# A change to a kernel

A Trainium2 kernel in raw Bass. Each change is traced through the code before it is run; then its result is given, and at the end why.

## The inputs

From the reference program:

~~~python
D_MODEL = 1024
BATCH = 1
SEQ = 256
DEPTH = 2
CTX_LEN = 256
GRID_W = 64
NORM_EPS = 1e-6
ROPE_THETA = 10000.0
GDN_HEADS = 8
GDN_DK = 64
GDN_DV = 64
GDN_CHUNK = 64
CONV_K = 5
SWA_Q_HEADS = 8
SWA_KV_HEADS = 2
SWA_HEAD_DIM = 64
SWA_WINDOW = 128
SWA_BLOCK = 128
MLA_HEADS = 8
MLA_Q_RANK = 384
MLA_KV_RANK = 256
MLA_NOPE = 64
MLA_ROPE = 32
MLA_V = 64
DIFF_HEADS = 4
DIFF_HEAD_DIM = 64
Q_BLOCK = 128
D_FF = 2816
N_EXPERTS = 8
TOP_K = 2
D_FF_EXPERT = 3584
N_EVEN = (DEPTH + 1) // 2
N_ODD = DEPTH // 2
GDN_QKV = GDN_HEADS * (2 * GDN_DK + GDN_DV)
GDN_Z = GDN_HEADS * GDN_DV
SWA_Q = SWA_Q_HEADS * SWA_HEAD_DIM
SWA_KV = SWA_KV_HEADS * SWA_HEAD_DIM
EVEN_COLS = (GDN_QKV, GDN_Z, 2 * GDN_HEADS, 2 * GDN_HEADS, SWA_Q, SWA_KV, SWA_KV)
EVEN_IN = sum(EVEN_COLS)
EVEN_MIX = GDN_Z + SWA_Q
DIFF_QK = DIFF_HEADS * 2 * DIFF_HEAD_DIM
DIFF_VW = DIFF_HEADS * 2 * DIFF_HEAD_DIM
ODD_COLS = (MLA_Q_RANK, MLA_KV_RANK, MLA_ROPE, DIFF_QK, DIFF_QK, DIFF_VW)
~~~

The reference program's inputs, by name, type and shape:

~~~text
x: float32 [1, 256, 1024]
c: float32 [1, 1024]
ctx: float32 [1, 256, 1024]
c_ctx: float32 [1024]
e_mod_w: float32 [1, 1024, 6144]
e_mod_b: float32 [1, 6144]
e_norms: float32 [1, 4, 1024]
e_w_in: float32 [1, 1024, 2848]
e_conv_w: float32 [1, 5, 1536]
e_a_log: float32 [1, 2, 8]
e_dt_bias: float32 [1, 2, 8]
e_gdn_norm: float32 [1, 64]
e_sink: float32 [1, 8]
e_w_out: float32 [1, 1024, 1024]
e_ffn_gate: float32 [1, 1024, 2816]
e_ffn_up: float32 [1, 1024, 2816]
e_ffn_down: float32 [1, 2816, 1024]
o_mod_w: float32 [1, 1024, 6144]
o_mod_b: float32 [1, 6144]
o_norms: float32 [1, 4, 1024]
o_w_in: float32 [1, 1024, 2208]
o_q_norm: float32 [1, 384]
o_kv_norm: float32 [1, 256]
o_w_uq: float32 [1, 384, 768]
o_w_ukv: float32 [1, 256, 1024]
o_lambda: float32 [1, 4, 64]
o_subln: float32 [1, 128]
o_w_out: float32 [1, 1024, 1024]
o_router: float32 [1, 1024, 8]
o_exp_gate: float32 [1, 8, 1024, 3584]
o_exp_up: float32 [1, 8, 1024, 3584]
o_exp_down: float32 [1, 8, 3584, 1024]
~~~

## The kernel

This version passes the check below. Parts that the changes do not touch are left out, as marked.

~~~python
from contextlib import ExitStack
import numpy as np
import concourse.bass as bass
from concourse import mybir
F32 = mybir.dt.float32
F32R = mybir.dt.float32r
I32 = mybir.dt.int32
ALU = mybir.AluOpType
ACT = mybir.ActivationFunctionType
AXX = mybir.AxisListType.X
P = 128
D = 1024
KB = D // P
TILES = 4
LAT = 2
# ... lines 16 to 18 left out
HD = 64
CH = 64
F_DENSE = 2816
F_EXP = 3584
EXPERTS = 8
# ... lines 24 to 75 left out
    c["earlier"] = np.tile((e[None, :] < e[:, None]).reshape(1, 64), (P, 1))
    return np.concatenate([np.asarray(c[n], np.float32).reshape(P, -1) for n, _ in CONST_PARTS], 1)
def shared_semaphores():
# ... lines 79 to 85 left out
    kind("turned", *((t + "_tr", 2 * n) for t, n in turns))
    for e in ("_evA", "_evD"):
        kind("turned" + e, *((t + e, n) for t, n in turns))
# ... lines 89 to 106 left out
class Tally:
    def __init__(self, sem):
        self.sem, self.n = sem, 0
    def add(self, ins, k=1):
        ins.then_inc(self.sem, k)
        self.n += k
def hybrid_trunk(nc, a, out):
    ctx = ExitStack()
    with ctx:
# ... lines 116 to 118 left out
        def S(name):
            name = SHARED.get(name, (name, 0))[0]
            if name not in sems:
                sems[name] = ctx.enter_context(nc.semaphore(name))
            return sems[name]
        def nth(name, n):
            return S(name), SHARED.get(name, (name, 0))[1] + n
# ... lines 126 to 133 left out
        ps = ctx.enter_context(nc.psum_tensor("ps", [P, 8, 512], F32))
# ... lines 135 to 159 left out
        modc = sb("modc", [P, 48, 2])
        modn = sb("modn", [P, 48, 2])
        mrow = sb("mrow", [2, 2, 512])
        scaleA = sb("scaleA", [P, KB, 2])
# ... lines 164 to 173 left out
        def place(slots=range(RING)):
# ... lines 175 to 178 left out
            slot_of.append(min(slots, key=lambda n: last[n]))
        def take(parts, freed_by, count, borrowed=None):
            stream.append((parts, freed_by, count, borrowed))
# ... lines 182 to 199 left out
        for n in range(11):
            i = len(stream)
            place()
            e_gu.append(take([(sv(i, 8, 256), kview(a["e_ffn_gate"][0], 256 * n, 256 * n + 256)),
# ... lines 204 to 207 left out
        for half in range(2):
            for n, (k0, k1) in enumerate(DOWN):
                i = len(stream)
                place()
                e_down.append(take([(sv(i, k1 - k0, 512), a["e_ffn_down"][0][k0 * P:k1 * P, :].rearrange(
# ... lines 213 to 217 left out
        for n, (c0, c1) in enumerate(O_CH):
            made += 2 if O_LAT[n] else 4
            o_in.append(simple(ow, c0, c1, "orow_made", made))
# ... lines 221 to 225 left out
        for i, (parts, *_r) in enumerate(stream):
            per_slot[slot_of[i]] += 16 * len(parts)
            landed_at.append(per_slot[slot_of[i]])
# ... lines 229 to 235 left out
        def phase_over(eng, name):
            eng.drain().then_inc(S("phase_over"), 1)
            phase_ended(eng, name)
        FCH = 512
        NCHUNK = F_EXP // FCH
        MO = BZ + 1024
        xn_l = M(MO, 2, D)
        fT = M(MO + 2048, KB, 256)
        xsT, xsH_r, xsL_r = M(MO + 4096, KB, P), R(MO + 2048, KB, P), R(MO + 4096, KB, P)
        xsH = xsH_r.bitcast(F32)
        hrow = M(MO + 5120, 2, FCH)
        hTH_r, hTL_r = R(MO + 6144, 2, 4, P), R(MO + 3072, 2, 4, P)
        hTH = hTH_r.bitcast(F32)
        ysb = M(MO + 7168, D)
        moe = M(MO + 8192, 2, D)
        pick = M(MO + 10240, 2, P)
        pickw = M(MO + 10496, 2, P)
        pickT = M(MO + 10752, 2, P)
        mtmp = M(MO + 11008, D)
        MRING, HRING, HALF = 7, 6, 2048
        wslot, wslot_r = ([at_(n * HALF, HALF) for n in range(MRING)] for at_ in (M, R))
        hslot_r = [R((MRING + n) * HALF, HALF) for n in range(HRING)]
        hslot = [h.bitcast(F32) for h in hslot_r]
        def parts_of(n, kind):
            k = 2 if kind == "d" else 4
            return tuple(b.rearrange("p (k n) -> p k n", k=k) for b in (hslot_r[n % HRING], wslot_r[n % MRING]))
        logit, rank = (sb(n, [P, 2, EXPERTS]) for n in ("logit", "rank"))
        sel16, gate16, posn16 = (sb(n, [P, 2, 2 * EXPERTS]) for n in ("sel", "gate", "posn"))
        sel, gate, posn = (b[:, :, 0:EXPERTS] for b in (sel16, gate16, posn16))
        pair = sb("pair", [P, 2, 64])
        router = sb("router", [P, KB, EXPERTS])
        ORDER = [(kind, 0, h) for kind in "gu" for h in range(2)]
        for c in range(1, NCHUNK):
            ORDER += [(kind, c, h) for kind in "gu" for h in range(2)] + [("d", c - 1, h) for h in range(2)]
        ORDER += [("d", NCHUNK - 1, h) for h in range(2)]
        UNITS = len(ORDER)
# ... lines 272 to 280 stand in the diff
        def passes(eng):
            eng.wait_ge(*nth("plan_ready", 1))
            return eng.value_load(plan_i[0:1, 15:16], min_val=EXPERTS, max_val=MAX_PASSES)
        def moe_sync(sp):
            wg, wu, wd = (a[n][0] for n in ("o_exp_gate", "o_exp_up", "o_exp_down"))
            wg, wu, wd = (w.rearrange("e d f -> (e d) f") for w in (wg, wu, wd))
            def weights(it, e):
                for n, (kind, c, h) in enumerate(ORDER):
                    sp.wait_ge(*nth("moe_read", it * UNITS + (n + 1)))
                    dst = wslot[n % MRING]
                    if kind == "d":
                        src = wd[bass.ds(e * F_EXP + (c * FCH + h * 2 * P), 2 * P), :].rearrange("(k p) n -> p k n", p=P)
                        dst = dst.rearrange("p (k n) -> p k n", k=2)
                    else:
                        w = wg if kind == "g" else wu
                        src = w[bass.ds(e * D + h * 4 * P, 4 * P), c * FCH:c * FCH + FCH].rearrange("(k p) n -> p k n", p=P)
                        dst = dst.rearrange("p (k n) -> p k n", k=4)
                    sp.dma_start(dst, src).then_inc(S(f"mlanded{n % MRING}"), 16)
            weights(0, 0)
            n_passes = passes(sp)
            with sp.Fori(1, n_passes) as it:
                weights(it, sp.value_load(plan_i[0:1, bass.ds(it, 1)], min_val=0, max_val=EXPERTS - 1))
        @block.sync
        def _(sp):
            sp.dma_start(const[:], a["consts"]).then_inc(S("const_in"), 16)
            sp.dma_start(rows1[0:8, :], a["c"].rearrange("a (k p) -> (a k) p", p=P)).then_inc(S("small_in"), 16)
            sp.dma_start(rows1[8:16, :], a["c_ctx"].rearrange("(k p) -> k p", p=P)).then_inc(S("small_in"), 16)
            sp.dma_start(rows1[16:64, :], a["e_mod_b"].rearrange("a (k p) -> (a k) p", p=P)).then_inc(S("small_in"), 16)
            sp.dma_start(rows1[64:112, :], a["o_mod_b"].rearrange("a (k p) -> (a k) p", p=P)).then_inc(S("small_in"), 16)
            sp.dma_start(rows2[0:32, :], a["e_norms"].rearrange("a m (k p) -> (a m k) p", p=P)).then_inc(S("small_in"), 16)
            sp.dma_start(rows2[32:64, :], a["o_norms"].rearrange("a m (k p) -> (a m k) p", p=P)).then_inc(S("small_in"), 16)
            sp.dma_start(rows2[64:124, :], a["e_conv_w"].rearrange("a m (k p) -> (a m k) p", p=P)).then_inc(S("small_in"), 16)
            sp.dma_start(rows3[0:3, :], a["o_q_norm"].rearrange("a (k p) -> (a k) p", p=P)).then_inc(S("small_in"), 16)
# ... lines 314 to 389 left out
        for t in ALL:
            for h in range(HEADS):
                nk = 256 if t < LAT else 512
                g = h // 4
                sw_jobs.append(dict(q=swq[0:HD, h, t * P:t * P + P], k=swk[0:HD, g, 0:nk], nk=nk, vw=HD,
                                    v=[rowbuf[:, b, 1184 + g * HD:1184 + g * HD + HD] for b in range(nk // P)],
                                    scale=HD ** -0.5, mask=band[:, t - LAT, :] if t >= LAT else None,
                                    sink=sink[:, h:h + 1], nsink=nsink[:, h:h + 1], out=qkvrow[:, t, 512 + h * HD:512 + h * HD + HD]))
        ml_jobs = []
        for t in range(2):
            for h in range(HEADS):
                ml_jobs.append(dict(q=qT1[0:96, h, t * P:t * P + P], k=kT1[0:96, h, :], nk=512, vw=HD,
                                    v=[rowkv[:, b, h * P + HD:h * P + P] for b in range(4)],
                                    scale=96 ** -0.5, mask=None, sink=None, out=cat1[:, t, h * HD:h * HD + HD]))
        rs = sb("rs", [P, 3, 64])
        @block.tensor
        def _(pe):
            def turn(bank, j, src, dst_p=P, cols=P):
                k = src.shape[0]
                return pe.transpose(ps[0:dst_p, bank, j * P:j * P + cols], src, ident[0:k, 0:k])
            def norm_T(tag, tiles, buf=tmp):
                for n in range(len(tiles)):
                    pe.wait_ge(*nth(tag + "_xn", n + 1))
                    for half in range(2):
                        if n >= 2:
                            pe.wait_ge(*nth(tag + ("_evA", "_evD")[half], n - 1))
                        for j in range(4):
                            ins = turn(2 * (n % 2) + half, j, buf[:, n % 2, (4 * half + j) * P:(4 * half + j + 1) * P])
                        ins.then_inc(S(tag + "_tr"), 1)
            def cat_T(tag, src, tiles):
                for n, t in enumerate(tiles):
                    for half in range(2):
                        if n >= 2:
                            pe.wait_ge(*nth(tag + ("_evA", "_evD")[half], n - 1))
                        for j in range(4):
                            ins = turn(2 * (n % 2) + half, j, src(t)[:, (4 * half + j) * P:(4 * half + j + 1) * P])
# ... lines 426 to 454 left out
            turn(0, 0, rows1[0:112, :], P, 112)
            turn(0, 1, rows2[0:124, :], P, 124)
            turn(0, 2, rows3[0:5, :], P, 5).then_inc(S("cols_tr"), 1)
# ... lines 458 to 469 left out
            def conv_turn(b):
# ... lines 471 to 473 left out
                for t in ALL:
                    ins = turn(4 + b % 2, t, sil_c[:, b % 2, t * P:t * P + P])
# ... lines 476 to 513 left out
            for seg in range(2):
# ... lines 515 to 525 left out
                for tl in range(2):
# ... lines 527 to 531 left out
                    for b in range(8):
# ... lines 533 to 538 left out
                        for j in range(4):
                            h = 4 * (b % 2) + j
                            if b < 4:
                                src = (k_, q_)[b // 2][:, h * HD:h * HD + HD]
                                ins = turn(b, j, src, HD)
                            else:
                                src = (kbgrow, qgrow)[(b - 4) // 2][:, h].rearrange("p d k -> p (d k)")
                                ins = turn(b, j, src)
# ... lines 547 to 549 left out
                    for kind in range(2):
                        for h in range(HEADS):
                            for c in range(2):
                                cs = slice(c * CH, c * CH + CH)
# ... lines 554 to 564 left out
                    for lv in range(6):
                        for d in range(2):
# ... lines 567 to 571 left out
                            for h in range(HEADS):
                                for c in range(2):
                                    cs, hs = slice(c * CH, c * CH + CH), slice(h * CH, h * CH + CH)
# ... lines 575 to 579 left out
                        for d in range(2):
# ... lines 581 to 583 left out
                            for which in range(2):
                                if which == 0 and lv == 5:
                                    continue
                                for h in range(HEADS):
                                    for c in range(2):
                                        cs, hs = slice(c * CH, c * CH + CH), slice(h * CH, h * CH + CH)
# ... lines 590 to 595 left out
                for n in range(4):
                    N = 4 * seg + n
                    where = []
                    for d in range(2):
                        s = n if d == 0 else 3 - n
                        where.append((s // 2, slice((s % 2) * CH, (s % 2) * CH + CH), slice(d * 64, d * 64 + 64)))
                    def each(bank, lhs, rhs, by_chunk_out):
                        for d in range(2):
                            tl, cs, ds_ = where[d]
                            for h in range(HEADS):
                                hs = slice(h * CH, h * CH + CH)
# ... lines 607 to 627 left out
            def attention(tag, jobs):
# ... lines 629 to 634 left out
                def turn_probs(n):
# ... lines 636 to 638 left out
                    for b in range(jobs[n]["nk"] // P):
                        ins = turn(2 + n % 2, b, prob[:, n % 2, b * P:b * P + P])
# ... lines 641 to 659 left out
            for h in range(10):
                if h >= 4:
                    pe.wait_ge(*nth("swtr_ev" + "AD"[h % 2], (h - 4) // 2 + 1))
                for t in ALL:
                    ins = turn(h % 4, t, rowbuf[:, t, 544 + h * HD:544 + h * HD + HD], HD)
# ... lines 665 to 724 left out
            for j in range(3):
                for t in range(2):
                    ins = turn(j, t, cq[:, t, j * P:j * P + P])
            ins.then_inc(S("lr_tr"), 1)
            for j in range(2):
                for t in ALL:
                    ins = turn(3 + j, t, ckvkr[:, t, j * P:j * P + P])
# ... lines 732 to 743 left out
            for h in range(16):
                if h >= 4:
                    pe.wait_ge(*nth("mtr_ev" + "AD"[h % 2], (h - 4) // 2 + 1))
                for t in (ALL if h < 8 else (0, 1)):
                    src = k96[:, t, h, :] if h < 8 else rowq[:, t, (h - 8) * 96:(h - 8) * 96 + 96]
                    ins = turn(h % 4, t, src, 96)
# ... lines 750 to 753 left out
            for h in range(16):
                if h >= 4:
                    pe.wait_ge(*nth("dtr_ev" + "AD"[h % 2], (h - 4) // 2 + 1))
                for t in (ALL if h < 8 else (0, 1)):
                    src = (dk[:, t] if h < 8 else dq[:, t])[:, (h % 8) * HD:(h % 8) * HD + HD]
                    ins = turn(h % 4, t, src, HD)
# ... lines 760 to 769 left out
            def dturn(n):
# ... lines 771 to 773 left out
                for b in range(4):
                    ins = turn(4 + n % 2, b, prob1[:, 2 * (n % 2), b * P:b * P + P])
# ... lines 776 to 781 left out
                if n + 2 < 8:
                    dscores(n + 2)
                if n + 1 < 8:
                    dturn(n + 1)
                pe.wait_ge(*nth("df_pt", n + 1))
                if n >= 2:
                    pe.wait_ge(*nth("df_o", n - 1))
                for b in range(4):
                    ins = pe.matmul(ps[:, 6 + n % 2, 0:P], probT1[:, n % 2, b * P:b * P + P], dv[:, b, h * P:h * P + P],
                                    start=(b == 0), stop=(b == 3))
                ins.then_inc(S("df_pv"), 1)
            phase_over(pe, "df")
            pe.wait_ge(*nth("subln", 1))
            cat_T("ooutc", lambda t: cat1[:, t - 2, :], LATS)
            pe.wait_ge(*nth("ooutc_evA", 2))
            pe.wait_ge(*nth("ooutc_evD", 2))
            gate_rows("o1", 1)
            phase_over(pe, "ocat")
            out_proj("oout", o_out, LATS, 2)
            pe.drain().then_inc(S("moe_read"), MRING)
            phase_over(pe, "omix")
            norm_T("on2", LATS, xn_l)
            pe.wait_ge(*nth("on2_evA", 2))
            pe.wait_ge(*nth("on2_evD", 2))
            for t in range(2):
                for k in range(KB):
                    ins = pe.matmul(ps[:, 4, t * 8:t * 8 + 8], fT[:, k, t * P:t * P + P], router[:, k, :],
                                    start=(k == 0), stop=(k == KB - 1))
            ins.then_inc(S("logits"), 1)
            pe.wait_ge(*nth("selected", 1))
            pe.matmul(ps[:, 5, 0:8], C("before"), sel[:, 0, :], start=True, stop=True)
            pe.matmul(ps[:, 5, 8:16], ones, sel[:, 0, :], start=True, stop=False)
            pe.matmul(ps[:, 5, 8:16], C("before"), sel[:, 1, :], start=False, stop=True)
# ... lines 815 to 838 stand in the diff
                def down(c):
                    for h in range(2):
                        split(UNIT_OF["d", c, h])
                        if h == 0:
                            pe.wait_ge(*nth("m_ht", it * NCHUNK + (c + 1)))
                        wh, wl = parts_of(UNIT_OF["d", c, h], "d")
                        for f in range(2):
                            first, last = c == 0 and h == 0 and f == 0, c == NCHUNK - 1 and h == 1 and f == 1
                            xh, xl = hTH_r[:, c % 2, 2 * h + f, :], hTL_r[:, c % 2, 2 * h + f, :]
                            for n, (x, w) in enumerate(((xh, wh), (xh, wl), (xl, wh))):
                                for o in range(2):
                                    ins = pe.matmul(ps[:, 4 + o, :], x, w[:, f, 512 * o:512 * o + 512],
                                                    start=first and n == 0, stop=last and n == 2)
                        ins.then_inc(S("moe_read"), 1)
                for c in range(NCHUNK):
                    for w in range(2):
                        if w == 1 and c >= 1:
                            hidden_turn(c - 1)
                        if c >= 2:
                            pe.wait_ge(*nth("m_h", it * NCHUNK + (c - 1)))
                        for h in range(2):
                            n = UNIT_OF["gu"[w], c, h]
                            split(n)
                            wh, wl = parts_of(n, "g")
                            for k in range(4):
                                xh, xl = xsH_r[:, 4 * h + k, :], xsL_r[:, 4 * h + k, :]
                                for m, (x, y) in enumerate(((xh, wh), (xh, wl), (xl, wh))):
# ... lines 866 to 881 stand in the diff
            def copy(dst, src):
                return act.activation(dst, src, ACT.Copy)
            def norm_T(tag, tiles, shift, dst):
                def square(n):
                    if n:
                        act.wait_ge(*nth(tag + "_ss", n))
                    act.activation(ps[:, 6:8, :], xr[:, tiles[n], :].rearrange("p (a b) -> p a b", a=2), ACT.Square,
                                   accum_out=st[:, n:n + 1]).then_inc(S(tag + "_ss"), 1)
                square(0)
                for n, t in enumerate(tiles):
                    if n + 1 < len(tiles):
                        square(n + 1)
                    act.wait_ge(*nth(tag + "_tr", 2 * n + 1))
                    for k in range(4):
                        ins = act.activation(dst(t)[:, k, :], ps[:, 2 * (n % 2), k * P:k * P + P], ACT.Identity,
                                             bias=modc[:, shift + k, cond_of(t):cond_of(t) + 1],
                                             scale=scaleA[:, k, cond_of(t):cond_of(t) + 1])
                    ins.then_inc(S(tag + "_evA"), 1)
            def cat_T(tag, tiles):
                for n, t in enumerate(tiles):
                    act.wait_ge(*nth(tag + "_tr", 2 * n + 1))
                    copy(aT[:, 0:4, t * P:t * P + P], ps[:, 2 * (n % 2), :].rearrange("p (k n) -> p k n", k=4))\
                        .then_inc(S(tag + "_evA"), 1)
            def gate_rows(tag, conds):
                for n in range(2 * conds):
                    act.wait_ge(*nth(tag + "_gr", n + 1))
                    copy(Gb[:, n // 2, 512 * (n % 2):512 * (n % 2) + 512], ps[:, n, :]).then_inc(S(tag + "_gev"), 1)
            def rows(made, ev, dsts, banks=4):
                for g, d in enumerate(dsts):
                    if g % 2 == 0:
                        act.wait_ge(*nth(made, g + 1))
                        copy(d, ps[:, g % banks, 0:d.shape[-1]]).then_inc(S(ev + "A"), 1)
            def squares(tag, ready, nt):
# ... lines 915 to 921 left out
            def mod_row(tag, u, bank):
# ... lines 923 to 925 left out
                copy(mrow[:, u % 2, :], ps[0:2, bank, :]).then_inc(S(tag + "_row"), 1)
            def mod_cols(tag, u, bank):
                act.wait_ge(*nth(tag + "_turned", u + 1))
                copy(modn[:, 4 * u:4 * u + 4, :], ps[:, bank, 0:8].rearrange("p (k c) -> p k c", c=2)).then_inc(S(tag + "_cols"), 1)
# ... lines 930 to 942 left out
            for b in range(12 + 2):
                if b < 12:
                    act.wait_ge(*nth("qkvT_made", b + 1))
                    copy(qkvT[:, b, :, 2:258], ps[:, b % 4, :].rearrange("p (s n) -> p s n", s=2)).then_inc(S("qkvT_ev"), 1)
# ... lines 947 to 951 left out
                if b >= 2:
                    act.wait_ge(*nth("conv_tr", b - 1))
                    copy(qkvrow[:, :, (b - 2) * P:(b - 2) * P + P], ps[:, 4 + b % 2, :].rearrange("p (t n) -> p t n", t=4))\
# ... lines 955 to 964 left out
            act.activation(gl_[:], ge_[:], ACT.Ln, bias=1.0).then_inc(S("g_ln"), 1)
            act.activation(gbeta[:], rowbuf[:, :, 528:544], ACT.Exp, scale=-1.0).then_inc(S("b_e"), 1)
            phase_over(act, "gprep")
            MOD_ROW, MOD_COLS = [(1, 1), (3, 0), (5, 0)], [(2, 0), (3, 1), (5, 1)]
            for seg in range(2):
                act.wait_ge(*nth("gh_mm", seg + 1))
                act.activation(eall[:], ps[:, 7, 0:96], ACT.Exp).then_inc(S("gh_exp"), 1)
                for tl in range(2):
                    t = 2 * seg + tl
                    dsts = [kTt[0:HD, 0:4, :], qTt[0:HD, 0:4, :], kbgT[:, tl, 0:4, :], qgT[:, tl, 0:4, :]]
                    for n, d in enumerate(dsts):
                        act.wait_ge(*nth("tr_done", 8 * t + 2 * n + 1))
                        copy(d, ps[0:d.shape[0], 2 * n, :].rearrange("p (h n) -> p h n", h=4)).then_inc(S("tr_evA"), 1)
# ... lines 978 to 981 left out
                    for lv in range(1, 6):
                        for d in range(2):
# ... lines 984 to 986 left out
                            copy(Yb[:, d], ps[:, d, :]).then_inc(S("inv_ye"), 1)
# ... lines 988 to 991 left out
                for n in range(4):
# ... lines 993 to 996 left out
                    copy(ox, ps[:, 1, :]).then_inc(S("sc_ox"), 1)
# ... lines 998 to 1000 left out
                    copy(vn, ps[:, 2, :]).then_inc(S("sc_vn"), 1)
# ... lines 1002 to 1009 left out
            def attention(tag, jobs):
                def exp(n):
# ... lines 1012 to 1016 left out
                    if j["sink"] is not None:
                        act.activation(st[:, 16 + n % 4:17 + n % 4], j["sink"], ACT.Exp, bias=nm)
                    act.activation(prob[:, n % 2, 0:j["nk"]], ps[:, n % 2, 0:j["nk"]], ACT.Exp, bias=nm, scale=j["scale"],
                                   accum_out=st[:, 12 + n % 4:13 + n % 4]).then_inc(S(tag + "_exp"), 1)
                def turned_out(n):
# ... lines 1022 to 1025 left out
                    copy(probT[:, n % 2, 0:nk], ps[:, 2 + n % 2, 0:nk]).then_inc(S(tag + "_pt"), 1)
# ... lines 1027 to 1034 left out
            def turned(tr, ev, dsts):
                for h, d in enumerate(dsts):
                    if h % 2 == 0:
                        act.wait_ge(*nth(tr, h + 1))
                        copy(d, ps[0:d.shape[0], h % 4, 0:d.shape[-1]]).then_inc(S(ev + "A"), 1)
            turned("swtr", "swtr_ev", sw_dst)
# ... lines 1041 to 1070 left out
            turned("mtr", "mtr_ev", mtr_dst)
# ... lines 1072 to 1076 left out
            turned("dtr", "dtr_ev", dtr_dst)
            phase_over(act, "dprep")
            def dexp(n):
                act.wait_ge(*nth("df_m", n + 1))
                if n >= 2:
                    act.wait_ge(*nth("df_t", n - 1))
                for w in range(2):
                    ins = act.activation(prob1[:, 2 * (n % 2) + w, :], ps[:, 2 * (n % 2) + w, :], ACT.Exp,
                                         bias=st[:, 8 + 2 * (n % 2) + w:9 + 2 * (n % 2) + w], scale=HD ** -0.5,
                                         accum_out=st[:, 12 + 2 * (n % 2) + w:13 + 2 * (n % 2) + w])
                ins.then_inc(S("df_exp"), 1)
            def dturned(n):
                act.wait_ge(*nth("df_t", n + 1))
                if n >= 2:
                    act.wait_ge(*nth("df_pv", n - 1))
                copy(probT1[:, n % 2, :], ps[:, 4 + n % 2, :]).then_inc(S("df_pt"), 1)
            dexp(0)
            dexp(1)
            dturned(0)
            for n in range(8):
                if n + 2 < 8:
                    dexp(n + 2)
                if n + 1 < 8:
                    dturned(n + 1)
            phase_over(act, "df")
            for t in range(2):
                ins = act.activation(tmp[:, t, 0:512], cat1[:, t, 512:1024], ACT.Square)
            ins.then_inc(S("sub_sq"), 1)
            cat_T("ooutc", LATS)
            gate_rows("o1", 1)
            phase_over(act, "ocat")
            squares(("oout_made", "o1_sq"), lambda half, t: 2 * half + t + 1, 2)
            phase_over(act, "omix")
            norm_T("on2", LATS, 24, lambda t: fT[:, :, (t - 2) * P:(t - 1) * P])
# ... lines 1111 to 1142 stand in the diff
                            copy(hTH_r[:, c % 2, :, :], ps[:, 6, :].rearrange("p (a b) -> p a b", a=4)).then_inc(S("m_htH"), 1)
                act.wait_ge(*nth("moe_read", it * UNITS + (MRING + UNITS)))
                for o in range(2):
                    ins = copy(ysb[:, 512 * o:512 * o + 512], ps[:, 4 + o, :])
                ins.then_inc(S("m_y"), 1)
            act.wait_ge(*nth("moe_done", 1))
            for t in range(2):
                act.activation(ps[:, 4 + 2 * t:6 + 2 * t, :], moe[:, t, :].rearrange("p (a b) -> p a b", a=2), ACT.Square,
                               accum_out=st[:, t:t + 1]).then_inc(S("o3_sq"), 1)
            gate_rows("o3", 1)
        @block.vector
        def _(v):
            tallies = {}
            def tally(name):
                if name not in tallies:
                    tallies[name] = Tally(S(name))
                return tallies[name]
            def link(ins, name="dve_order"):
                tally(name).add(ins)
                v.wait_ge(*nth(name, tally(name).n))
            def signal(ins, name):
                tally(name).add(ins)
            def power(dst, src, eps):
                n = src.shape[1] * (src.shape[2] if len(src.shape) == 3 else 1)
                x, y, w = rs[:, 0, 0:n], rs[:, 1, 0:n], rs[:, 2, 0:n]
                like = lambda b: b.rearrange("p (t h) -> p t h", h=src.shape[2]) if len(src.shape) == 3 else b
                link(v.tensor_scalar(like(x), src, eps, None, ALU.add))
                link(v.tensor_scalar(w.bitcast(I32), x.bitcast(I32), 1, None, ALU.logical_shift_right))
                link(v.tensor_scalar(y.bitcast(I32), w.bitcast(I32), -1.0, float(0x5f3759df), ALU.mult, ALU.add))
                for step in range(3):
                    if n == 1:
                        link(v.tensor_scalar(w, y, y, x, ALU.mult, ALU.mult))
                    else:
                        link(v.tensor_tensor(w, y, y, ALU.mult))
                        link(v.tensor_tensor(w, w, x, ALU.mult))
                    link(v.tensor_scalar(w, w, -0.5, 1.5, ALU.mult, ALU.add))
                    link(v.tensor_tensor(dst if step == 2 else like(y), like(y), like(w), ALU.mult))
            def norm_T(tag, tiles, shift, dst, buf=tmp):
# ... lines 1181 to 1188 left out
                for n, t in enumerate(tiles):
# ... lines 1190 to 1193 left out
                    for k in range(4, 8):
                        ins = v.tensor_scalar(dst(t)[:, k, :], ps[:, 2 * (n % 2) + 1, (k - 4) * P:(k - 3) * P],
                                              scaleA[:, k, c:c + 1], modc[:, shift + k, c:c + 1], ALU.mult, ALU.add)
# ... lines 1197 to 1202 left out
            def new_modulation(tag, bias):
                v.wait_ge(*nth(tag + "_cols", 12))
                link(v.tensor_tensor(modc[:], modn[:], bch(bias, 2), ALU.add))
            def scale_columns(at, norms):
                link(v.scalar_tensor_tensor(scaleA[:], modc[:, at:at + 8, :], 1.0, bch(norms, 2), ALU.add, ALU.mult))
            def gate_diag(tag, at, norms, conds):
                link(v.scalar_tensor_tensor(gatec[:], modc[:, at:at + 8, :], SQRT_D, bch(norms, 2), ALU.mult, ALU.mult))
# ... lines 1210 to 1218 left out
            def turned(tr, ev, dsts):
# ... lines 1220 to 1223 left out
            def residual(tag, rows_tag, tiles, gate_tag, gates):
                nt = len(tiles)
                v.wait_ge(*nth(gate_tag + "_gev", gates))
                for t in range(nt):
                    v.wait_ge(*nth(tag, nt + t + 1))
                    link(v.tensor_tensor(st[:, 24 + t:25 + t], st[:, t:t + 1], st[:, 4 + t:5 + t], ALU.add))
                    power(st[:, 28 + t:29 + t], st[:, 24 + t:25 + t], D * EPS)
                    c = cond_of(tiles[t])
                    for half in range(2):
                        hs = slice(512 * half, 512 * half + 512)
                        link(v.scalar_tensor_tensor(tmp[:, half, 0:512], ps[:, 4 * half + t, :], st[:, 28 + t:29 + t],
                                                    Gb[:, c, hs], ALU.mult, ALU.mult))
                        link(v.tensor_tensor(xr[:, tiles[t], hs], xr[:, tiles[t], hs], tmp[:, half, 0:512], ALU.add))
            def rope(x, cos, sin, heads, n, t, b1, b2):
# ... lines 1238 to 1246 left out
                link(v.tensor_tensor(x, b1v, b2[:, 0:heads * n].rearrange("p (h d) -> p h d", h=heads), ALU.add))
# ... lines 1248 to 1261 left out
            for b in range(12):
# ... lines 1263 to 1269 left out
                for j in range(1, 5):
                    ins = v.scalar_tensor_tensor(acc, qkvT[:, b, :, j:j + 256], cols2[:, 64 + 12 * j + b:65 + 12 * j + b], acc,
                                                 ALU.mult, ALU.add)
# ... lines 1273 to 1277 left out
            link(v.tensor_tensor(gx[:], rowbuf[:, :, 512:528], bcm(dtb, TILES), ALU.add))
            signal(v.scalar_tensor_tensor(ge_[:], gx[:], -1.0, gx[:], ALU.mult, ALU.min), "g_abs")
            for t in ALL:
                v.wait_ge(*nth("qk_sq", t + 1))
                link(v.tensor_reduce(gst[:, t, :], tmp[:, t % 2, :].rearrange("p (h d) -> p h d", h=16), AXX, ALU.add), "qk_red")
# ... lines 1283 to 1289 left out
            link(v.scalar_tensor_tensor(gg[:], gx[:], 0.0, gl_[:], ALU.max, ALU.add))
            link(v.scalar_tensor_tensor(gg[:], gg[:], -1.0, bcm(ea[:], TILES), ALU.mult, ALU.mult))
            v.wait_ge(*nth("b_e", 1))
            link(v.tensor_scalar(gbeta[:], gbeta[:], 1.0, None, ALU.add))
# ... lines 1294 to 1298 left out
            for seg in range(2):
                v.wait_ge(*nth("gh_exp", seg + 1))
                for tl in range(2):
# ... lines 1302 to 1322 left out
                    for d in range(2):
                        link(v.tensor_tensor(hv(kt[:, tl, d]), k_, bch(eall[:, 32 * tl + 16 + 8 * d:32 * tl + 24 + 8 * d], HD), ALU.mult))
                        for c in range(2):
                            cs = slice(c * CH, c * CH + CH)
# ... lines 1327 to 1353 left out
                for n in range(4):
# ... lines 1355 to 1360 left out
                    link(v.tensor_tensor(Sst, Sst, ps[:, 4, :], ALU.add), "sc_s")
                    v.wait_ge(*nth("sc_ox", N + 1))
                    v.wait_ge(*nth("sc_o2", N + 1))
                    link(v.tensor_tensor(ostep[:, n, :], ox, ps[:, 3, :], ALU.add), "sc_ost")
                for s in range(4):
                    cs = slice((s % 2) * CH, (s % 2) * CH + CH)
                    link(v.tensor_tensor(qkvrow[cs, 2 * seg + s // 2, 0:512], ostep[cs, s, :], ostep[cs, 3 - s, :], ALU.add), "o_comb")
                phase_over(v, f"seg{seg}")
            for t in ALL:
                v.wait_ge(*nth("o_sq", t + 1))
                link(v.tensor_reduce(st[:, 32:40], tmp[:, 0, 0:512].rearrange("p (h d) -> p h d", h=HEADS), AXX, ALU.add))
# ... lines 1372 to 1378 left out
            def attention(tag, jobs):
                def maxes(n):
                    j = jobs[n]
                    v.wait_ge(*nth(tag + "_s", n + 1))
                    if j["mask"] is not None:
                        link(v.tensor_tensor(ps[:, n % 2, 256:512], ps[:, n % 2, 256:512], j["mask"], ALU.add))
                    link(v.tensor_reduce(st[:, 24 + n % 4:25 + n % 4], ps[:, n % 2, 0:j["nk"]], AXX, ALU.max))
                    nm, mx = st[:, 8 + n % 4:9 + n % 4], st[:, 24 + n % 4:25 + n % 4]
                    if j["sink"] is not None:
                        signal(v.tensor_scalar(nm, mx, -j["scale"], j["nsink"], ALU.mult, ALU.min), tag + "_m")
                    else:
                        signal(v.tensor_scalar(nm, mx, -j["scale"], None, ALU.mult), tag + "_m")
                maxes(0)
                maxes(1)
                for n, j in enumerate(jobs):
# ... lines 1394 to 1397 left out
                    if j["sink"] is not None:
                        link(v.tensor_tensor(st[:, 28 + n % 4:29 + n % 4], den, st[:, 16 + n % 4:17 + n % 4], ALU.add))
# ... lines 1400 to 1406 left out
            v.drain().then_inc(S("swrope"), 1)
            turned("swtr", "swtr_ev", sw_dst)
# ... lines 1409 to 1457 left out
            turned("mtr", "mtr_ev", mtr_dst)
# ... lines 1459 to 1464 left out
            signal(v.tensor_reduce(lam[:, 0:2], lbuf, AXX, ALU.add), "lam_s")
            v.wait_ge(*nth("lam_e", 1))
            link(v.tensor_tensor(lam[:, 2:3], lam[:, 1:2], lam[:, 0:1], ALU.subtract))
            link(v.tensor_scalar(lam[:, 3:4], lam[:, 2:3], -LAM_INIT, None, ALU.add))
            turned("dtr", "dtr_ev", dtr_dst)
# ... lines 1470 to 1475 left out
            def dcombine(n):
# ... lines 1477 to 1481 left out
                link(v.scalar_tensor_tensor(prob1[:, b, :], prob1[:, b + 1, :], st[:, 18:19], prob1[:, b, :], ALU.mult, ALU.add), "df_a")
# ... lines 1483 to 1495 left out
            for t in range(2):
                link(v.tensor_reduce(st[:, 32 + 4 * t:36 + 4 * t], tmp[:, t, 0:512].rearrange("p (h d) -> p h d", h=4), AXX, ALU.add))
# ... lines 1498 to 1509 left out
            norm_T("on2", LATS, 24, lambda t: fT[:, :, (t - 2) * P:(t - 1) * P], xn_l)
            v.wait_ge(*nth("logits", 1))
            link(v.tensor_copy(logit[:], ps[:, 4, 0:16].rearrange("p (t e) -> p t e", t=2)))
            for t in range(2):
# ... lines 1514 to 1517 left out
                link(v.tensor_tensor(pair[:, 1, :], pair[:, 1, :], C("earlier"), ALU.mult))
                link(v.tensor_tensor(pair[:, 0, :], pair[:, 0, :], pair[:, 1, :], ALU.add))
                link(v.tensor_reduce(rank[:, t, :], p0, AXX, ALU.add))
                link(v.tensor_reduce(st[:, 50 + t:51 + t], l, AXX, ALU.max))
                link(v.tensor_scalar(gate[:, t, :], l, st[:, 50 + t:51 + t], None, ALU.subtract))
            signal(v.tensor_scalar(sel, rank[:], 1.5, None, ALU.is_lt), "selected")
            v.wait_ge(*nth("selected", 1))
            v.drain().then_inc(S("lg_sub"), 1)
            v.wait_ge(*nth("lg_exp", 1))
            link(v.tensor_tensor(gate, gate, sel, ALU.mult))
            link(v.tensor_reduce(st[:, 52:54], gate, AXX, ALU.add))
            link(v.reciprocal(st[:, 54:56], st[:, 52:54]))
            link(v.tensor_tensor(gate, gate, bch(st[:, 54:56], 8), ALU.mult))
            v.wait_ge(*nth("positions", 1))
            link(v.tensor_copy(posn, ps[:, 5, 0:16].rearrange("p (t e) -> p t e", t=2)))
            link(v.memset(moe[:], 0.0))
            big, nth_big, weighed = plan_w[:, 0:8], plan_w[:, 8:16], plan_w[:, 16:24]
            count_to = C("iota")[0:1, 0:EXPERTS]
            link(v.tensor_scalar(big, ps[0:1, 5, 16:24], float(P), None, ALU.is_gt))
            link(v.tensor_tensor(by_pair, bcm(big, 8), C("earlier")[0:1].rearrange("p (e j) -> p e j", e=8), ALU.mult))
            link(v.tensor_reduce(nth_big, by_pair, AXX, ALU.add))
            link(v.tensor_tensor(weighed, big, count_to, ALU.mult))
            again = MAX_PASSES - EXPERTS
            link(v.tensor_tensor(by_pair[:, 0:again], bcm(nth_big, again), bch(C("iota")[0:1, 0:again], 8), ALU.is_equal))
            link(v.tensor_tensor(by_pair[:, 0:again], by_pair[:, 0:again], bcm(weighed, again), ALU.mult))
            link(v.memset(plan[:], 0.0))
            link(v.tensor_copy(plan[:, 0:8], count_to))
            link(v.tensor_copy(plan[:, 16:24], count_to))
            link(v.tensor_reduce(plan[:, 8:8 + again], by_pair[:, 0:again], AXX, ALU.add))
            link(v.tensor_scalar(plan[:, 24:24 + again], plan[:, 8:8 + again], float(EXPERTS), None, ALU.add))
            link(v.tensor_reduce(st[0:1, 56:57], big, AXX, ALU.add))
            link(v.tensor_scalar(plan[:, 15:16], st[0:1, 56:57], float(EXPERTS), None, ALU.add))
            link(v.tensor_copy(plan_i[:], plan[:]), "plan_ready")
            v.tensor_copy(sel16[:, :, 8:16], sel)
# ... lines 1552 to 1560 stand in the diff
                v.wait_ge(*nth("m_p1", it * 2 + 2))
# ... lines 1562 to 1574 stand in the diff
                    v.tensor_tensor(wslot_r[n % MRING], w, hslot[n % HRING], ALU.subtract).then_inc(S("m_lo"), 1)
                    for c, what in BESIDE[n]:
                        if what == "gated":
                            v.wait_ge(*nth("m_silu", it * NCHUNK + (c + 1)))
                            if c >= 2:
# ... lines 1580 to 1594 stand in the diff
            v.wait_ge(*nth("o3_sq", 2))
            power(st[:, 16:18], st[:, 0:2], D * EPS)
            for t in range(2):
                link(v.scalar_tensor_tensor(mtmp, moe[:, t, :], st[:, 16 + t:17 + t], Gb[:, 0, :], ALU.mult, ALU.mult))
                link(v.tensor_tensor(xr[:, 2 + t, :], xr[:, 2 + t, :], mtmp, ALU.add), "result")
_INS = ['x', 'c', 'ctx', 'c_ctx', 'e_mod_w', 'e_mod_b', 'e_norms', 'e_w_in', 'e_conv_w', 'e_a_log', 'e_dt_bias',
        'e_gdn_norm', 'e_sink', 'e_w_out', 'e_ffn_gate', 'e_ffn_up', 'e_ffn_down', 'o_mod_w', 'o_mod_b', 'o_norms',
        'o_w_in', 'o_q_norm', 'o_kv_norm', 'o_w_uq', 'o_w_ukv', 'o_lambda', 'o_subln', 'o_w_out', 'o_router',
        'o_exp_gate', 'o_exp_up', 'o_exp_down']
def kernel(**inputs):
    import numpy as _np
    import concourse.bacc as _bacc
    from concourse import mybir as _mybir
    from concourse.bass_utils import run_bass_kernel_spmd as _run
    nc = _bacc.Bacc("TRN2", target_bir_lowering=False, num_devices=1)
    arrays, aps = {}, {}
    for name in _INS:
        arr = _np.ascontiguousarray(inputs[name])
        arrays[f"in_{name}"] = arr
        aps[name] = nc.dram_tensor(f"in_{name}", arr.shape, _mybir.dt.from_np(arr.dtype), kind="ExternalInput").ap()
    arrays["shape_consts"] = shape_constants()
    aps["consts"] = nc.dram_tensor("shape_consts", (P, N_CONST), F32, kind="ExternalInput").ap()
    out = nc.dram_tensor("out", (1, 256, D), F32, kind="ExternalOutput").ap()
    hybrid_trunk(nc, aps, out)
    r = _run(nc, [arrays], core_ids=[0])
    return r.results[0]["out"]
~~~

## The check

Each version is built for the chip and then run in the instruction-level simulator with its race detector on. The run must end, and the outputs must be finite and agree with the reference within bounds. A version can fail by a data race, a semaphore race, a deadlock, NaN or inf, wrong values, a read of memory that it has not written, or a refusal by the build. The simulator fills memory that was never written with NaN and refuses most reads of bytes that still belong to an earlier tile. The race detector takes semaphore waits and drains, with what follows from them, as order. Queue order serves between TensorE's matmuls and transposes, except in the row-tile case below; on another engine it does not order a compute instruction's write after an earlier compute instruction's read, whatever the distance. It also counts as data races, when nothing orders them, two engines on one PSUM bank and 32-partition quadrant, reads included; two matmuls from different row tiles of one tiling mode into one bank and quadrant; and two Pool instructions in which different Q7 cores both read or both write the same 16 partitions, the cores being counted from each operand's start partition. A wait on an engine's compute instruction covers its earlier compute instructions. Most reads of SBUF or PSUM bytes last written under another tensor's name are refused, padding included.

## Change 1, to the kernel above

~~~diff
--- before.py
+++ after.py
@@ -272,9 +272,14 @@
         UNIT_OF = {k: n for n, k in enumerate(ORDER)}
         LEAD = 3
         BESIDE = {n: [] for n in range(UNITS)}
+        SCATTER_BANKS = (slice(2, 4), slice(6, 8))
         for c in range(NCHUNK):
             BESIDE[min(UNIT_OF["u", c, 1] + LEAD, UNITS - 2)].append((c, "gated"))
             BESIDE[UNIT_OF["g", c + 1, 1] + LEAD if c + 1 < NCHUNK else UNITS - 1].append((c, "turned"))
+        BESIDE[1].append((0, "sum"))
+        BESIDE[UNIT_OF["u", 0, 1] + LEAD].append((0, "weights"))
+        BESIDE[UNITS // 2].append((0, "pick"))
+        BESIDE[UNITS - 2].append((0, "gathered"))
         MAX_PASSES = EXPERTS + 2 * SEQ // (P + 1)
         plan = sb("plan", [1, 32])
         plan_i = ctx.enter_context(nc.sbuf_tensor("plan_i", [1, 32], I32))
@@ -815,24 +820,23 @@
             pe.matmul(ps[:, 5, 16:24], ones, sel[:, 0, :], start=True, stop=False)
             pe.matmul(ps[:, 5, 16:24], ones, sel[:, 1, :], start=False, stop=True).then_inc(S("positions"), 1)
             phase_over(pe, "route")
-            n_passes = passes(pe)
-            with pe.Fori(0, n_passes) as it:
+            def gather(it):
                 pe.wait_ge(*nth("m_pick", it + 1))
                 for k in range(KB):
                     for t in range(2):
-                        ins = pe.matmul(ps[:, k // 4, (k % 4) * P:(k % 4 + 1) * P], xn_l[:, t, k * P:k * P + P], pick[:, t, :],
+                        ins = pe.matmul(ps[:, (7, 3)[k // 4], (k % 4) * P:(k % 4 + 1) * P], xn_l[:, t, k * P:k * P + P], pick[:, t, :],
                                         start=(t == 0), stop=(t == 1))
                 ins.then_inc(S("m_gath"), 1)
-                for t in range(2):
-                    ins = turn(6, t, pickw[:, t, :])
-                ins.then_inc(S("m_pt"), 1)
+            gather(0)
+            pe.wait_ge(*nth("m_xsA", 1))
+            n_passes = passes(pe)
+            with pe.Fori(0, n_passes) as it:
                 pe.wait_ge(*nth("m_xsL", it + 1))
                 def split(n):
                     pe.wait_ge(*nth("m_lo", it * UNITS + (n + 1)))
                 def hidden_turn(c):
                     pe.wait_ge(*nth("m_h", it * NCHUNK + (c + 1)))
-                    if c >= 1:
-                        pe.wait_ge(*nth("m_ht", it * NCHUNK + c))
+                    pe.wait_ge(*(nth("m_ht", it * NCHUNK + c) if c else nth("m_pte", it + 1)))
                     for j in range(4):
                         ins = turn(6, j, hrow[:, c % 2, j * P:j * P + P])
                     ins.then_inc(S("m_tr"), 1)
@@ -866,16 +870,24 @@
                                     ins = pe.matmul(ps[:, 2 * (c % 2) + w, :], x, y[:, k, :],
                                                     start=(h == 0 and k == 0 and m == 0), stop=(h == 1 and k == 3 and m == 2))
                             ins.then_inc(S("moe_read"), 1)
+                    if c == 0:
+                        pe.wait_ge(*nth("m_acc", it + 1))
+                        for t in range(2):
+                            ins = turn(6, t, pickw[:, t, :])
+                        ins.then_inc(S("m_pt"), 1)
+                    if c == NCHUNK - 1:
+                        gather(it + 1)
                     if c >= 1:
                         down(c - 1)
                 hidden_turn(NCHUNK - 1)
                 down(NCHUNK - 1)
                 pe.wait_ge(*nth("m_y", it + 1))
+                pe.wait_ge(*nth("m_xsL", it + 2))
                 for t in range(2):
                     for o in range(2):
-                        ins = pe.matmul(ps[:, 2 * t + o, :], pickT[:, t, :], ysb[:, 512 * o:512 * o + 512], start=True, stop=True)
+                        ins = pe.matmul(ps[:, (2, 6)[t] + o, :], pickT[:, t, :], ysb[:, 512 * o:512 * o + 512], start=True, stop=True)
                 ins.then_inc(S("m_sc"), 1)
-                pe.wait_ge(*nth("m_acc", it + 1))
+            pe.wait_ge(*nth("moe_done", 1))
             gate_rows("o3", 1)
         @block.scalar
         def _(act):
@@ -1111,32 +1123,36 @@
             act.wait_ge(*nth("lg_sub", 1))
             act.activation(gate, gate, ACT.Exp).then_inc(S("lg_exp"), 1)
             phase_over(act, "route")
+            def gathered(it):
+                act.wait_ge(*nth("m_gath", it + 1))
+                for k in range(4):
+                    ins = act.activation(xsT[:, k, :], ps[:, 7, k * P:k * P + P], ACT.Identity,
+                                         bias=modc[:, 24 + k, 0:1], scale=scaleA[:, k, 0:1])
+                ins.then_inc(S("m_xsA"), 1)
+                act.wait_ge(*nth("m_xsA", it + 1))
+                act.wait_ge(*nth("m_xsD", it + 1))
+                copy(xsH_r, xsT).then_inc(S("m_xsH"), 1)
+            gathered(0)
             n_passes = passes(act)
             with act.Fori(0, n_passes) as it:
                 def split(n):
                     act.wait_ge(*nth(f"mlanded{n % MRING}", it * (UNITS // MRING * 16) + (16 * (n // MRING) + 16)))
                     act.wait_ge(*nth("moe_read", it * UNITS + (n + 1 + MRING - HRING)))
                     copy(hslot_r[n % HRING], wslot[n % MRING]).then_inc(S("m_hi"), 1)
-                split(0)
-                act.wait_ge(*nth("m_pt", it + 1))
-                copy(pickT, ps[:, 6, 0:256].rearrange("p (a b) -> p a b", a=2)).then_inc(S("m_pte"), 1)
-                for k in range(4):
-                    ins = act.activation(xsT[:, k, :], ps[:, 0, k * P:k * P + P], ACT.Identity,
-                                         bias=modc[:, 24 + k, 0:1], scale=scaleA[:, k, 0:1])
-                ins.then_inc(S("m_xsA"), 1)
-                act.wait_ge(*nth("m_xsA", it + 1))
-                act.wait_ge(*nth("m_xsD", it + 1))
-                copy(xsH_r, xsT).then_inc(S("m_xsH"), 1)
                 for n in range(UNITS):
-                    if n:
-                        split(n)
+                    split(n)
                     for c, what in BESIDE[n]:
                         if what == "gated":
                             act.wait_ge(*nth("moe_read", it * UNITS + (MRING + UNIT_OF["u", c, 1] + 1)))
                             if c >= 2:
                                 act.wait_ge(*nth("m_h", it * NCHUNK + (c - 1)))
                             act.activation(msil[:, c % 2, :], ps[:, 2 * (c % 2), :], ACT.Silu).then_inc(S("m_silu"), 1)
-                        else:
+                        elif what == "weights":
+                            act.wait_ge(*nth("m_pt", it + 1))
+                            copy(pickT, ps[:, 6, 0:256].rearrange("p (a b) -> p a b", a=2)).then_inc(S("m_pte"), 1)
+                        elif what == "gathered":
+                            gathered(it + 1)
+                        elif what == "turned":
                             act.wait_ge(*nth("m_tr", it * NCHUNK + (c + 1)))
                             if c >= 2:
                                 act.wait_ge(*nth("moe_read", it * UNITS + (MRING + UNIT_OF["d", c - 2, 1] + 1)))
@@ -1552,9 +1568,7 @@
             v.tensor_copy(gate16[:, :, 8:16], gate)
             link(v.tensor_scalar(posn16[:, :, 8:16], posn, float(-P), None, ALU.add))
             phase_over(v, "route")
-            n_passes = passes(v)
-            with v.Fori(0, n_passes) as it:
-                e = v.value_load(plan_i[0:1, bass.ds(it + 16, 1)], min_val=0, max_val=2 * EXPERTS - 1)
+            def pick_tokens(it, e):
                 for t in range(2):
                     v.tensor_scalar(pick[:, t, :], C("iota"), posn16[:, t, bass.ds(e, 1)], sel16[:, t, bass.ds(e, 1)],
                                     ALU.is_equal, ALU.mult).then_inc(S("m_p1"), 1)
@@ -1562,13 +1576,31 @@
                 for t in range(2):
                     ins = v.tensor_scalar(pickw[:, t, :], pick[:, t, :], gate16[:, t, bass.ds(e, 1)], None, ALU.mult)
                 ins.then_inc(S("m_pick"), 1)
+            def gathered(it):
                 v.wait_ge(*nth("m_gath", it + 1))
                 for k in range(4, 8):
-                    ins = v.tensor_scalar(xsT[:, k, :], ps[:, 1, (k - 4) * P:(k - 3) * P], scaleA[:, k, 0:1],
+                    ins = v.tensor_scalar(xsT[:, k, :], ps[:, 3, (k - 4) * P:(k - 3) * P], scaleA[:, k, 0:1],
                                           modc[:, 24 + k, 0:1], ALU.mult, ALU.add)
                 ins.then_inc(S("m_xsD"), 1)
                 v.wait_ge(*nth("m_xsH", it + 1))
                 v.tensor_tensor(xsL_r, xsT, xsH, ALU.subtract).then_inc(S("m_xsL"), 1)
+            def add_pass(it):
+                v.wait_ge(*nth("m_sc", it + 1))
+                for t in range(2):
+                    m2 = moe[:, t, :].rearrange("p (a b) -> p a b", a=2)
+                    ins = v.tensor_tensor(m2, m2, ps[:, SCATTER_BANKS[t], :], ALU.add)
+                ins.then_inc(S("m_acc"), 1)
+            pick_tokens(0, 0)
+            gathered(0)
+            v.wait_ge(*nth("m_xsL", 1))
+            for t in range(2):
+                ins = v.memset(ps[:, SCATTER_BANKS[t], :], 0.0)
+                ins.then_inc(S("m_sc0"), 1)
+            v.wait_ge(*nth("m_sc0", 2))
+            v.drain().then_inc(S("m_sc"), 1)
+            n_passes = passes(v)
+            with v.Fori(0, n_passes) as it:
+                e_next = v.value_load(plan_i[0:1, bass.ds(it + 17, 1)], min_val=0, max_val=2 * EXPERTS - 1)
                 for n in range(UNITS):
                     v.wait_ge(*nth("m_hi", it * UNITS + (n + 1)))
                     w = wslot[n % MRING]
@@ -1580,15 +1612,18 @@
                                 v.wait_ge(*nth("m_tr", it * NCHUNK + (c - 1)))
                             v.tensor_tensor(hrow[:, c % 2, :], msil[:, c % 2, :], ps[:, 2 * (c % 2) + 1, :], ALU.mult)\
                                 .then_inc(S("m_h"), 1)
-                        else:
+                        elif what == "sum":
+                            add_pass(it)
+                        elif what == "pick":
+                            v.wait_ge(*nth("m_pt", it + 1))
+                            pick_tokens(it + 1, e_next)
+                        elif what == "gathered":
+                            gathered(it + 1)
+                        elif what == "turned":
                             v.wait_ge(*nth("m_htH", it * NCHUNK + (c + 1)))
                             v.tensor_tensor(hTL_r[:, c % 2, :, :], ps[:, 6, :].rearrange("p (a b) -> p a b", a=4),
                                             hTH[:, c % 2, :, :], ALU.subtract).then_inc(S("m_ht"), 1)
-                v.wait_ge(*nth("m_sc", it + 1))
-                for t in range(2):
-                    m2 = moe[:, t, :].rearrange("p (a b) -> p a b", a=2)
-                    ins = v.tensor_tensor(m2, m2, ps[:, 2 * t:2 * t + 2, :], ALU.add)
-                ins.then_inc(S("m_acc"), 1)
+            add_pass(n_passes)
             link(v.drain(), "moe_done")
             gate_diag("o3", 40, cols2[:, 56:64], 1)
             v.wait_ge(*nth("o3_gev", 2))
~~~

### Trace

1. Hunks in order.
   - Setup: adds `SCATTER_BANKS` (2-3, 6-7) and four `BESIDE` entries: sum, weights, pick, gathered.
   - PE: `gather` moves to banks 7 and 3, once before the loop and then at c == 6. The `pickw` turn moves to after chunk 0. `hidden_turn(0)` waits `m_pte`. The scatter waits `m_xsL` it+2 and uses banks 2, 3, 6, 7. The tail waits `moe_done`.
   - Act: `gathered(0)` before the loop, and branches for "weights", "gathered" and "turned".
   - Vector: `pick_tokens`, `gathered` and `add_pass`; two memsets counted on `m_sc0`, and a drain that raises `m_sc`; `e_next` from `it + 17`; `add_pass(n_passes)` after the loop.

2. Numbers. NCHUNK = 3584/512 = 7, and UNITS = 4 + 6*6 + 2 = 42. Units for c ≥ 1 start at 4+6(c-1): g, g, u, u, d, d. So c = 6 has g 34-35, u 36-37, d5 38-39, d6 40-41. `BESIDE`: gated 0 at 6, gated c at 4+6c, gated 6 at 40; turned c at 8+6c, turned 6 at 41. New: sum at 1, weights at 6 (after gated 0), pick at 21, gathered at 40 (after gated 6). Each engine's branches take the kinds it handles and skip the others.

3. Does `gather(it + 1)` at c == 6 overwrite a live bank 3? Chunk 5 (odd) put its up product there, read by the Vector gated step. PE passed `hidden_turn(5)`, waiting `m_h` it*7+6, which is that read. Bank 7 last held the scatter of the pass before; `add_pass(it)` read it, and PE waited `m_acc` it+1 after chunk 0. Both banks are free.

4. Is the gather drained before the scatter rewrites 3 and 7? Act reads bank 7 and raises `m_xsA`, then `m_xsH`; Vector reads bank 3, waits `m_xsH`, and raises `m_xsL`. PE's `m_xsL` it+2 covers both. Bank 2 was read by silu for chunk 5, behind the same `m_h`. Bank 6 is read by turned 6, and `down(6)` waits `m_ht` it*7+7. The scatter targets are clear.

5. Can the next pass write banks 0-3 or 6 while `add_pass` reads 2, 3, 6, 7? Chunk 0 writes only banks 0 and 1, whose chunk 6 readers ended before `m_h` it*7+7. Only after `m_acc` it+1 come the turn into bank 6 and chunk 1 into banks 2 and 3. `hidden_turn(0)` then waits `m_pte`, so act has read bank 6. No two engines meet on a bank.

6. SBUF overwrites by `gathered(it + 1)`. xsT and xsL share MO+4096; xsH is at MO+2048..3072, below hTL at 3072. All chunk 6 gate and up matmuls precede the gather on PE; the Trainium skill's tensor page says matmuls complete in program order, so `m_gath` it+2 proves that xsH and xsL are no longer read. Act's copy waits `m_xsA` and `m_xsD`, and the in-place subtract waits `m_xsH`. This closes.

7. `pick_tokens(it + 1, e_next)` at unit 21. `pick` was read by the gather for this pass, and Vector waited its `m_gath` it+1 in the earlier `gathered`. `pickw` was read by the turn; `m_pt` it+1 is waited first. The inner `m_p1` wait is (it+1)*2+2 for two increments per call: 2, 4, 6. `pickT` is rewritten at act unit 6 after `m_pt`, which follows the prior scatter on PE; `ysb` is rewritten later still. At the scatter, `pickT` is the current pass's, because `pickw` for it+1 is not turned before the next chunk 0.

8. Index range of `it + 17`. MAX_PASSES = 8 + 1024//129 = 15 (the kernel's SEQ is 512), so it ≤ 14 and the index ≤ 31 of 32. Entries 16-23 hold 0..7, 24-30 hold plan+8, and 31 is the zero of the memset. All lie in 0..15, and `posn16`, `sel16` and `gate16` are filled in both halves. Pass 0 uses e = 0, which equals plan_i[16]. The surplus gather after the last pass is finite and never scattered.

9. `m_sc` now has two incrementers. Can a wait be met by the wrong one? The drain gives 1, and `add_pass(0)` waits 1. PE's first increment comes after `m_acc` 1, which Vector issues after that wait. `add_pass(1)` waits 2 and `add_pass(n)` waits n+1, matching 1 + n. The increments are ordered.

10. The memset before the loop. `m_xsL` 1 orders it after Vector's own bank 3 reads and act's bank 7 reads. Older users of 2 and 6 (the on2 norm) lie behind `m_xsH`, act's queue and the route waits. Each memset increments `m_sc0`, the indentation putting `then_inc` inside the loop, so a wait for 2 is right. It is an fp32 PSUM write, legal for Vector. Later matmuls there use start=True, so stale has_written bits do not matter; `add_pass(0)` adds written zeros.

11. Accumulating `moe` across passes on Vector: is there a read after write without a wait? `add_pass(it)` waits `m_sc` from a PE scatter that followed `m_acc` it. The memset of `moe` is linked. The final add runs before `link(v.drain(), "moe_done")`. Closed.

12. Deadlock, pass start. Vector unit 1 needs `m_hi` it*42+2 and the previous scatter, and act has left the previous pass by then. PE waits `m_acc` after unit 3, whose lo is made after Vector's sum. Act unit 6 issues silu 0, then waits `m_pt`, which PE gives after `m_acc`. PE needs splits up to 5 before `hidden_turn(0)`, all already issued.

13. Deadlock, pass end. Act split 40 needs `moe_read` it*42+42, that is 35 units read, up to unit 34. Gated 6 needs unit 37, and unit 36 needs `hidden_turn(5)`, fed at unit 34. The gather needs `m_pick` from unit 21. `down(5)` needs turned 5 from unit 38. Act and Vector meet in gathered through `m_xsD` and `m_xsH` with no loop. Unit 41, `m_y` and the scatter follow.

14. Tail. PE waits `moe_done` in place of `m_acc`, a later point. Act's squares into banks 4-7 follow `moe_done`, after the last read of 6-7. The line table behind `SHARED` is left out, so offsets for `m_pte` and `m_sc` cannot be checked; the printed `nth` applies the same offset to every wait on a name.

15. Weighing. No fault was found. The riskiest new access is the early gather into banks 3 and 7, closed by `m_h` it*7+6, `m_acc` it+1 and `m_xsL` it+2. The two-source `m_sc` comes next and closes on `m_acc`. The arithmetic is unchanged except for an added zero. The forecast is a pass, with the unseen semaphore table as the residual doubt.

Verdict before the run: it passes the check (chance of passing: 87 in 100).

### Result

The version passed the check.

## Why change 1 passed

A near version failed with a data race:

~~~text
PsumBankConflict: PSUM bank conflict (core 0): DVE READ(ps) and the earlier PE WRITE(ps) both use PSUM bank 1, partitions 0-31, and nothing orders them: the earlier instruction is PE instruction #5478 and engine DVE is only synchronized with PE instructions through #5462.
Prior Instruction I-7138 :  PE Matmult out=[dt.float32@ps_set+896:[[4096, 128], [1, 128]]] in=[dt.float32@mem_set+39168:[[42368, 128], [1, 128]], dt.float32@mem_set+30720:[[42368, 128], [1, 128]]] start_tensor_calc=False stop_tensor_calc=True tile_size=(128, 128) tile_position=(0, 0)  update:S[m_gath]++1
[cut]
~~~

From that version to this one:

~~~diff
--- before.py
+++ after.py
@@ -273,5 +273,5 @@
         LEAD = 3
         BESIDE = {n: [] for n in range(UNITS)}
-        SCATTER_BANKS = (slice(1, 4, 2), slice(6, 8))
+        SCATTER_BANKS = (slice(2, 4), slice(6, 8))
         for c in range(NCHUNK):
             BESIDE[min(UNIT_OF["u", c, 1] + LEAD, UNITS - 2)].append((c, "gated"))
@@ -825,5 +825,5 @@
                 for k in range(KB):
                     for t in range(2):
-                        ins = pe.matmul(ps[:, (7, 1)[k // 4], (k % 4) * P:(k % 4 + 1) * P], xn_l[:, t, k * P:k * P + P], pick[:, t, :],
+                        ins = pe.matmul(ps[:, (7, 3)[k // 4], (k % 4) * P:(k % 4 + 1) * P], xn_l[:, t, k * P:k * P + P], pick[:, t, :],
                                         start=(t == 0), stop=(t == 1))
                 ins.then_inc(S("m_gath"), 1)
@@ -886,5 +886,5 @@
                 for t in range(2):
                     for o in range(2):
-                        ins = pe.matmul(ps[:, ((1, 3), (6, 7))[t][o], :], pickT[:, t, :], ysb[:, 512 * o:512 * o + 512], start=True, stop=True)
+                        ins = pe.matmul(ps[:, (2, 6)[t] + o, :], pickT[:, t, :], ysb[:, 512 * o:512 * o + 512], start=True, stop=True)
                 ins.then_inc(S("m_sc"), 1)
             pe.wait_ge(*nth("moe_done", 1))
@@ -1580,5 +1580,5 @@
                 v.wait_ge(*nth("m_gath", it + 1))
                 for k in range(4, 8):
-                    ins = v.tensor_scalar(xsT[:, k, :], ps[:, 1, (k - 4) * P:(k - 3) * P], scaleA[:, k, 0:1],
+                    ins = v.tensor_scalar(xsT[:, k, :], ps[:, 3, (k - 4) * P:(k - 3) * P], scaleA[:, k, 0:1],
                                           modc[:, 24 + k, 0:1], ALU.mult, ALU.add)
                 ins.then_inc(S("m_xsD"), 1)
~~~

The place most easily broken is `gather(it + 1)` under `if c == NCHUNK - 1`, which writes PSUM while chunk 6 is unfinished. Chunk c puts its gate product in bank `2 * (c % 2)` and its up product in the next, so chunk 6 holds 0 and 1, unread when the gather is issued. `(7, 3)[k // 4]` avoids both. Bank 3's last product, from chunk 5, was consumed before `m_h` reached it*7+6, which PE awaits in `hidden_turn(5)`. Bank 7 is released by `m_acc` it+1.

The near version wrote `(7, 1)[k // 4]`. Its message names a PE write at `ps_set+896`, bank 1 column 384, carrying `m_gath`: the gather's last matmul. Vector was synchronized through #5462, and a gather has 8 * 2 = 16 matmuls, giving #5478. So #5462 is likely the last up matmul of chunk 6, and the unnamed read likely the gated product's `ps[:, 2 * (c % 2) + 1, :]`, ordered only through `m_silu`. The rule comes from the message: two engines on one bank and quadrant need order. The Trainium skill's PSUM page states the same collision hazard for the chip. By the code, `start=(t == 0)` would also overwrite the up product. In the kernel before the change, the gather stood at the top of a pass, after `m_acc`.

The trace in hindsight. The forecast was right. Steps 3 and 5 decided it: bank 3 holds chunk 5's product and is released by `m_h` it*7+6, while banks 0 and 1 belong to chunk 6 until `m_h` it*7+7. The recounts hold: 42 units, gated 6 and gathered both at unit 40, plan index at most 31, 35 units read before split 40, and `m_sc` reaching 1 + n. Step 14 rested on left-out lines for the semaphore table, and step 10 only loosely names the waits behind older users of banks 2 and 6. The pass settles both doubts for the simulator only; a chip run is not shown.

To carry over. When a gather for the next pass is moved into the last chunk of the current one, work out by parity which PSUM banks that chunk's products still occupy, and find for each bank the gather writes the wait covering its last reader.
